# A change to a kernel

A Trainium2 kernel in raw Bass. Each change is traced through the code before it is run; then its result is given, and at the end why.

## The inputs

From the reference program:

~~~python
D_MODEL = 1024
BATCH = 1
SEQ = 2048
DEPTH = 2
DEC_BATCH = 1
DEC_SEQ = 32
PAST_LEN = 1024
CHUNK = 64
N_HEADS = 16
HEAD_DIM = 64
N_KV_HEADS = 4
GQA_GROUP = N_HEADS // N_KV_HEADS
ATTN_WIDTH = N_HEADS * HEAD_DIM
KV_WIDTH = N_KV_HEADS * HEAD_DIM
WINDOW = 128
WINDOW_CHUNKS = WINDOW // CHUNK
POOL_WIDTH = D_MODEL
POOL_WINDOWS = (2, 4, 8, 16)
N_POOL_GROUPS = len(POOL_WINDOWS)
POOL_GROUP_WIDTH = POOL_WIDTH // N_POOL_GROUPS
POOL_HIST = max(POOL_WINDOWS) - 1
N_POOL_LAYERS = (DEPTH + 1) // 2
N_ATTN_LAYERS = DEPTH // 2
NORM_EPS = 1e-6
MASK_VALUE = -1e30
kernel_name = "chunk_streaming_pool_swa_hybrid_step"
_drawn_inputs = setup_inputs
def setup_inputs(seed: int = 0) -> dict:
    key = jax.random.key(seed)
    ks = jax.random.split(key, 18)
    nrm = jax.random.normal
    f32 = jnp.float32
    return {
        "x_prompt": nrm(ks[0], (BATCH, SEQ, D_MODEL), f32),
        "x_sample": nrm(ks[1], (DEC_BATCH, DEC_SEQ, D_MODEL), f32),
        "c_prompt": nrm(ks[2], (BATCH, D_MODEL), f32),
        "c_sample": nrm(ks[3], (DEC_BATCH, D_MODEL), f32),
        "cache_pool": nrm(ks[4], (N_POOL_LAYERS, DEC_BATCH, POOL_HIST, POOL_WIDTH), f32),
        "cache_k": nrm(ks[5], (N_ATTN_LAYERS, DEC_BATCH, min(WINDOW, PAST_LEN), N_KV_HEADS, HEAD_DIM), f32),
        "cache_v": nrm(ks[6], (N_ATTN_LAYERS, DEC_BATCH, min(WINDOW, PAST_LEN), N_KV_HEADS, HEAD_DIM), f32),
        "norm_g": 1.0 + 0.1 * nrm(ks[7], (DEPTH, D_MODEL), f32),
        "ada_w": 0.5 * D_MODEL ** -0.5 * nrm(ks[8], (DEPTH, D_MODEL, 3 * D_MODEL), f32),
        "ada_b": 0.02 * nrm(ks[9], (DEPTH, 3 * D_MODEL), f32),
        "pool_w_in": D_MODEL ** -0.5 * nrm(ks[10], (N_POOL_LAYERS, D_MODEL, 2 * POOL_WIDTH), f32),
        "pool_w_grp": POOL_GROUP_WIDTH ** -0.5 * nrm(ks[11], (N_POOL_LAYERS, N_POOL_GROUPS, POOL_GROUP_WIDTH, POOL_GROUP_WIDTH), f32),
        "pool_scale": 1.0 + 0.1 * nrm(ks[12], (N_POOL_LAYERS, POOL_WIDTH), f32),
        "pool_w_out": POOL_WIDTH ** -0.5 * nrm(ks[13], (N_POOL_LAYERS, POOL_WIDTH, D_MODEL), f32),
        "attn_w_in": D_MODEL ** -0.5 * nrm(ks[14], (N_ATTN_LAYERS, D_MODEL, 2 * ATTN_WIDTH + 2 * KV_WIDTH), f32),
        "attn_sinks": nrm(ks[15], (N_ATTN_LAYERS, N_HEADS), f32),
        "attn_w_out": ATTN_WIDTH ** -0.5 * nrm(ks[16], (N_ATTN_LAYERS, ATTN_WIDTH, D_MODEL), f32),
        "final_g": 1.0 + 0.1 * nrm(ks[17], (D_MODEL,), f32),
    }
def setup_inputs(seed=0):
    import zlib
    import numpy as np
    out = dict(_drawn_inputs(seed))
    spreads = {}
    factors = {'cache_pool': 2.731, 'pool_scale': 3.215, 'attn_sinks': 8.0}
    for name, (base, spread) in spreads.items():
        noise = np.random.default_rng([zlib.crc32(name.encode()), seed]).standard_normal(out[name].shape)
        drawn = base * np.exp(spread * noise) if base else spread * noise
        out[name] = __import__('jax').numpy.asarray(drawn.astype(out[name].dtype))
    for name, factor in factors.items():
        out[name] = (out[name] * factor).astype(out[name].dtype)
    return out
~~~

## The kernel

This version passes the check below. Parts that the changes do not touch are left out, as marked.

~~~python
from contextlib import ExitStack
import concourse.bass as bass
from concourse import mybir
F32 = mybir.dt.float32
F32R = mybir.dt.float32r
I32 = mybir.dt.int32
ALU = mybir.AluOpType
ACT = mybir.ActivationFunctionType
AX_X = mybir.AxisListType.X
P = 128
D_MODEL = 1024
KT = D_MODEL // P
SEQ = 2048
PART = 512
PARTS = SEQ // PART
SAMPLE = 32
COLS = PART + SAMPLE
TILES = PART // P
GROUPS = 4
WINDOWS = (2, 4, 8, 16)
HIST = 16
HEADS = 16
HEAD_DIM = 64
WINDOW = 128
EPS = 1e-6
BIG = 1e33
RING = 4
AHEAD = 2
LANDING = 4
CHUNKS = 3
FORE = 2
EARLY = 24
SHIFT = 2
LOWEST = -3e38
U_PROMPT = 2 * HIST
U_SAMPLE = U_PROMPT + PART + 2 * HIST
U_COLS = U_SAMPLE + SAMPLE
S_COLS = HIST + PART + HIST + SAMPLE
K_CACHE = WINDOW + PART
K_NEW = K_CACHE + WINDOW
K_COLS = K_NEW + SAMPLE
R_ADA_B, R_NORM, R_FINAL, R_POOL, R_C, R_ALL = 0, 48, 64, 72, 80, 96
def slope(h):
    return 2.0 ** (-8.0 * (h + 1) / HEADS)
def spans(c0, w):
    out = []
    if c0 < PART:
        out.append((c0, min(w, PART - c0), 0))
    if c0 + w > PART:
        s = max(c0, PART)
        out.append((s, c0 + w - s, 1))
    return out
class Schedule:
    def __init__(self):
        self.tiles, self.units, self.items, self.steps = [], [], [], []
        self.last_unit = {}
        self.mods = [(0, 1), (0, 0), (0, 2), (1, 1), (1, 0), (1, 2)]
        self.first = 2 * KT
        self.ada_next = 0
        self.splits = 0
        self.stage = 0
        self.rotation, self.last_in = 0, {}
        for p in range(PARTS):
            self.pool(p)
            self.stage += 1
        for p in range(PARTS):
            self.attention(p)
            self.stage += 1
        names = {}
        for j, t in enumerate(self.tiles):
            names.setdefault(t, []).append(j)
        self.home = [names[t][0] for t in self.tiles]
        self.fore = [names[t][0] for t in self.tiles[PARTS * len(names) // 2:]][:EARLY]
        self.kept = [j for j in range(len(self.tiles)) if self.home[j] == j]
        self.steps = [s for s in self.steps if s[0] != "W" or (s[1] < len(self.tiles) and self.home[s[1]] == s[1] and s[1] not in self.fore)]
        load_after = {self.last_unit[j - RING]: j for j in range(RING, len(self.tiles))}
        steps, self.steps = self.steps, []
        for st in steps:
            self.steps.append(st)
            if st[0] == "U" and st[3] == KT and st[1] in load_after:
                self.steps.append(("WL", load_after[st[1]]))
        seen = {}
        for u in self.units:
            for kind in (u["kind"], "proj" if u["kind"] in ("u", "gate", "kv", "q", "agate") else None,
                         "anygate" if u["kind"] in ("gate", "agate") else None):
                if kind:
                    u["nth_" + kind] = seen.get(kind, 0) + 1
                    seen[kind] = seen.get(kind, 0) + 1
    def split_to(self, j):
        while self.splits <= j:
            self.steps.append(("W", self.splits))
            self.splits += 1
    def tile(self, name):
        self.tiles.append(name)
        return len(self.tiles) - 1
    def group(self, p, j, kind, **more):
        made = []
        for b, (c0, w) in enumerate(self.blocks(p)):
            u = len(self.units)
            if kind == "out" and more["layer"] and len(self.opened) in self.extra_banks(p):
                bank = len(self.opened)
            else:
                bank = self.rotation
                self.rotation = (self.rotation + 1) % 3
            if kind == "out" and more["layer"]:
                self.opened.append(u)
            self.units.append(dict(u=u, s=self.stage, p=p, j=j, kind=kind, b=b, c0=c0, w=w, bank=bank, prev=self.last_in.get(bank), **more))
            self.last_in[bank] = u
            made.append(u)
        self.last_unit[j] = made[-1]
        return made
    def project(self, u, k_from=0, k_to=KT, split=None):
        self.steps.append(("U", u, k_from, k_to))
        if k_to == KT and self.units[u]["b"] == 0:
            self.split_to((self.units[u]["j"] if split is None else split) + AHEAD)
    def ada(self, count=1):
        for _ in range(count):
            i = self.ada_next
            self.ada_next += 1
            self.steps.append(("ADA", i))
            if i % KT == KT - 1:
                self.steps.append(("MR", i // KT))
    def early(self, p, n):
        if p:
            i = EARLY // 3 * (p - 1) + n
            self.steps.append(("FW", i))
    def early_out(self, p, n):
        if p:
            i = EARLY // 3 * (p - 1) + n
            self.steps.append(("FS", i))
            if i + FORE < EARLY:
                self.steps.append(("FL", i + FORE))
    def extra_banks(self, p):
        return (3,) if p else (3, 4)
    def blocks(self, p):
        return [(0, COLS // 2), (COLS // 2, COLS // 2)] if p == 0 else [(0, PART)]
    def out_rows(self, p):
        return ([TILES] if p == 0 else []) + list(range(TILES))
    def pool(self, p):
        s = self.steps
        n_tok = TILES + (p == 0)
        if p == 0:
            for t in range(2):
                s.append(("XL", p, t))
            for i in range(self.first):
                self.ada()
                if i == 1:
                    s.append(("HC",))
                if i == KT + 1:
                    s.append(("MT", 0))
                if i % 2 == 0 and i // 2 - 1 in range(n_tok):
                    t = i // 2 - 1
                    s.append(("XT", p, t))
                    s.append(("XS", p, t))
                    if t + 2 < n_tok:
                        s.append(("XL", p, t + 2))
                if i >= self.first - 4:
                    for k in range(2):
                        s.append(("HS", 0, 2 * (i - self.first + 4) + k))
            self.split_to(AHEAD - 1)
            s.append(("MT", 1))
            s.append(("SH", 0))
        opening = [0]
        pending = []
        def emit(us):
            for u in us:
                self.project(u)
                e = [("E1", u)]
                opening[0] += 1
                if p == 0 and opening[0] == 1:
                    s.append(("NA", 0, 0))
                    pending.extend(e)
                    continue
                if p == 0 and opening[0] == 2:
                    s.append(("NB", 0))
                    s.extend(pending)
                if p and opening[0] == 1:
                    s.append(("NA", p - 1, 1))
                s.extend(e)
        if p == 1:
            for i in range(FORE):
                s.append(("FL", i))
        for g in range(GROUPS):
            for i in range(2):
                emit(self.group(p, self.tile(("pin", 2 * g + i)), "u", n=2 * g + i, g=g, i=i))
                if i == 0:
                    self.early(p, 2 * g)
                else:
# ... lines 189 to 196 left out
            for i in range(2):
                us = self.group(p, self.tile(("pin", KT + 2 * g + i)), "gate", n=KT + 2 * g + i, g=g, i=i)
# ... lines 199 to 217 left out
            j = self.tile(("grp", g))
# ... lines 219 to 238 left out
    def next_attention(self, p):
        heads = [("HS", PARTS + p, k) for k in range(KT)]
        return [[("XA", p)]], {3: heads[:2], 4: heads[2:4], 5: heads[4:6] + [("DG", p)], 6: heads[6:] + [("NB", PARTS + p)]}
    def out_units(self, name, layer, p, plan, behind):
        s = self.steps
        order, made = [], []
        def finish(u, k_from=0):
            self.project(u, k_from)
            s.append(("E1", u))
            if layer == 0 and self.units[u]["b"] == len(self.blocks(p)) - 1:
                if made:
                    s.append(("XM", p, made[-1]))
                made.append(self.units[u]["n"])
        top = 3 + len(self.extra_banks(p)) if layer else 3
        for n in range(KT):
            j = self.tile((name, n))
# ... lines 255 to 278 left out
    def attention(self, p):
        s = self.steps
        self.opened = []
        kinds = [(0, 1), (2, 3)] + ([(4,)] if p == 0 else [])
        queue, to_norm = [None, None, None], []
# ... lines 284 to 287 left out
        def item(g, hp, tiles):
            a = len(self.items)
            self.items.append(dict(a=a, p=p, g=g, hp=hp, tiles=tiles, sample=tiles == (4,)))
            return a
# ... lines 292 to 295 left out
                if self.items[a]["tiles"][0] == 0 and (self.items[a]["g"], self.items[a]["hp"]) != (0, 0):
# ... lines 297 to 319 left out
        for g in range(GROUPS):
            n = 2 * KT + 5 * g
            for what, tile, kind, ks, more in (
# ... lines 323 to 329 left out
                us = self.group(p, self.tile(tile), kind, **more)
# ... lines 331 to 355 left out
def trunk_kernel(nc, I, O):
    sched = Schedule()
    tiles, units, items, steps = sched.tiles, sched.units, sched.items, sched.steps
    with ExitStack() as ctx:
        def sb(name, shape, dt=F32):
            return ctx.enter_context(nc.sbuf_tensor(name, shape, dt))
        def ps(name, shape):
            return ctx.enter_context(nc.psum_tensor(name, shape, F32))
        def sem(name):
            return ctx.enter_context(nc.semaphore(name))
        x_even, x_odd = sb("x_even", [P, KT, COLS]), sb("x_odd", [P, KT, PART])
        h_all_hi = sb("h_all_hi", [P, KT, SHIFT + COLS], F32R)
        h_all_lo = sb("h_all_lo", [P, KT, SHIFT + COLS], F32R)
        y_hi, y_lo = sb("y_hi", [P, KT, COLS], F32R), sb("y_lo", [P, KT, COLS], F32R)
        w_hi = sb("w_hi", [P, RING, KT * P], F32R)
        with nc.sbuf_tensor("w_raw", [P, RING, KT * P], F32) as w_raw:
            pass
        w_lo = sb("w_lo", [P, RING, KT * P], F32R)
        x_in = x_odd[:, 0:4, :].rearrange("p (a b) c -> p a (b c)", a=2)
        x_spare = x_odd[:, 4:8, :].rearrange("p (a b) c -> p a (b c)", a=2)
        work = sb("work", [P, 2, 4 * 256])
        q_st = sb("q_st", [P, 4, COLS], F32R)
        with nc.sbuf_tensor("chunks", [P, CHUNKS, 1024], F32) as chunks:
            with nc.sbuf_tensor("fore_raw", [P, FORE, 1024], F32) as fore_raw, nc.sbuf_tensor("fore_hi", [P, FORE, 1024], F32R) as fore_hi:
# ... lines 380 to 385 left out
        silu_g = sb("silu_g", [P, 2, COLS])
# ... lines 387 to 416 left out
        h_hi, h_lo = h_all_hi[:, :, SHIFT:], h_all_lo[:, :, SHIFT:]
        og = acc[:, 0:256]
        bias_flat = bias[:, :, :].rearrange("p a b -> p (a b)")
        hist_rows, mod_rows = bias_flat[0:HIST - 1, :], bias_flat[:, 0:512]
        offsets = kv_t[:, 0:2 * WINDOW]
        landing = [x_spare[:, 0, :], x_spare[:, 1, :], work[:, 0, :], work[:, 1, :]] + [chunks[:, i, :] for i in range(CHUNKS)]
        c_pairs = c_s[:, :].rearrange("p (v k) -> p k v", v=2)
        h_half = sq[0:HEAD_DIM, 0:PART]
        ps_u = [ps(f"ps_u{i}", [P, 512]) for i in range(3)]
        ps_s, ps_t, ps_o = ps("ps_s", [P, 2, 512]), ps("ps_t", [P, 2, 512]), ps("ps_o", [P, 512])
        s_flat = ps_s[:, :, :].rearrange("p a b -> p (a b)")
        t_flat = ps_t[:, :, :].rearrange("p a b -> p (a b)")
        mod_bank = [ps_u[0][:, :], ps_u[2][:, :]] + [ps_s[:, m % 2, :] for m in range(2, 6)]
        mod_turn = [ps_u[0] if m == 0 else ps_o for m in range(6)]
        const_loaded = sem("const_loaded")
        pool_const, dve_const = sem("pool_const"), sem("dve_const")
# ... lines 433 to 438 left out
        mod_rows_ready, mod_turned, shift_ready = sem("mod_rows_ready"), sem("mod_turned"), sem("shift_ready")
        w_kept = [sem(f"w_kept{i}") for i in range(RING)]
        w_fetched = [sem(f"w_fetched{i}") for i in range(RING)]
        w_hi_ready, w_lo_ready, ada_done = sem("w_hi_ready"), sem("w_lo_ready"), sem("ada_done")
        prm_turned, prm_ready, c_tanh, c_ready, mod_ready = (
            sem("prm_turned"), sem("prm_ready"), sem("c_tanh"), sem("c_ready"), sem("mod_ready"))
        x_loaded = [sem("x_loaded0"), sem("x_loaded1")]
        x_turned, x_put_act, x_put_dve, x_squared = sem("x_turned"), sem("x_put_act"), sem("x_put_dve"), sem("x_squared")
        h_hi_ready, h_lo_ready = sem("h_hi_ready"), sem("h_lo_ready")
        ssum_done, var_ready, rstd_ready, diag_ready, rstd_spread, rb_ready = (
            sem("ssum_done"), sem("var_ready"), sem("rstd_ready"), sem("diag_ready"), sem("rstd_spread"), sem("rb_ready"))
        unit_done, scaled, biased, tanh_ready, gate_ready = (
            sem("unit_done"), sem("scaled"), sem("biased"), sem("tanh_ready"), sem("gate_ready"))
# ... lines 452 to 471 left out
        w_hi_dram = nc.dram_tensor("w_hi_kept", (len(kept), P, KT * P), F32, kind="Internal").ap()
        w_lo_dram = nc.dram_tensor("w_lo_kept", (len(kept), P, KT * P), F32, kind="Internal").ap()
        x_mid = nc.dram_tensor("x_mid", (PARTS, P, KT, COLS), F32, kind="Internal").ap()
        def own(j):
            return home[j] == j and j not in fore
        def splits(j):
            return sum(1 for i in kept if i <= j and own(i))
        def keeps(j):
            return sum(1 for i in kept if i <= j and i % RING == j % RING and own(i))
        def fore_done(eng):
            for i in range(FORE):
                eng.wait_ge(fore_kept[i], 32 * sum(1 for n in range(EARLY) if n % FORE == i))
            eng.wait_ge(ada_done, KT * len(sched.mods))
        def fetches(j):
            return sum(1 for i in range(j + 1) if i % RING == j % RING and not own(i))
        def tile_used(eng, j):
            eng.wait_ge(unit_done, sched.last_unit[j] + 1)
        first = sched.first
        mod_at = {m: i + 1 for i, m in enumerate(sched.mods)}
        def ada_slot(i):
            return (i % LANDING, i // LANDING + 1) if i < first else (LANDING + (i - first) % CHUNKS, (i - first) // CHUNKS + 1)
        def bank_of(u):
            return ps_u[u["bank"]][:, shifts(u):512] if u["bank"] < 3 else ps_s[:, u["bank"] - 3, :]
        def shifts(u):
            return SHIFT if u["p"] == 0 and u["b"] == 0 and u["kind"] in ("u", "gate", "kv", "q", "agate") else 0
# ... lines 497 to 502 left out
        def x_of(p):
            return x_odd if p % 2 else x_even
        def x_halves(p, t):
            if p:
                return ("act", "dve")
            return ("act", "act") if t % 2 == 0 else ("dve", "dve")
# ... lines 509 to 517 left out
        def ft_bank(p, t):
            return "s" if ft_nth[(p, t)] == 0 or (p == PARTS - 1 and ft_nth[(p, t)] % 2 == 0) else "t"
# ... lines 520 to 526 left out
        def nat_free(eng, key):
            before = sum(nat_size[k] for k in nat_order[:nat_order.index(key)])
            if before:
                eng.wait_ge(nat_stored, before)
        def rows_stored(eng, i, n):
            count = len([m for m in range(n) if m % 4 == i])
            if count:
                eng.wait_ge(y_stored[i], 16 * count)
        norm_order = [s[1:] for s in steps if s[0] == "NA"]
        def norms(p, r):
            return norm_order.index((p, r)) + 1
        def summed(p, r):
            return p + 1 if r == 1 else PARTS + p + 1
        def x_row(p, t):
            return x_in if p == 0 else work
        def part_stored(eng, p):
            for i in range(4):
                rows_stored(eng, i, ft_at[(p, TILES - 1)] + 1)
        def out_row(p, t):
            if t == TILES:
                return silu_g[:, :, :].rearrange("p a c -> p (a c)")[:, 0:D_MODEL].rearrange("p (k c) -> p k c", k=KT)
            return x_of(p)[:, :, t * P:(t + 1) * P]
        def z_buf(u):
            return sq if u["m"] else acc
        def cols(p):
            return COLS if p == 0 else PART
        def tok_span(t):
            return (COLS - P, P - SAMPLE) if t == TILES else (t * P, 0)
        def x_banks(p, t):
            return (ps_t[:, 0, :], ps_t[:, 1, :]) if t % 2 else (ps_s[:, 0, :], ps_s[:, 1, :])
        def item_blocks(it):
            out = []
            for n, t in enumerate(it["tiles"]):
                for e in range(2):
                    out.append((2 * n + e, t, e, WINDOW if (it["p"] == 0 and t == 0) else 0))
            return out
        def score_block(it, at, k0):
            c = at // 2 * 256
            return ps_s[:, at % 2, c:c + WINDOW + SAMPLE] if it["sample"] else ps_s[:, at % 2, c + k0:c + 256]
        def span_of(it):
            if it["sample"]:
                return 0, 4 * SAMPLE
            return (256 if (it["p"] == 0 and it["tiles"][0] == 0) else 0), 1024
# ... lines 570 to 575 left out
        def _(sp):
# ... lines 577 to 594 left out
            def load_tile(j):
                t = tiles[j]
                if j >= RING:
                    tile_used(sp, j - RING)
                    if own(j - RING):
                        sp.wait_ge(w_kept[j % RING], 32 * keeps(j - RING))
                load_raw(t, w_raw[:, j % RING, :], raw_loaded[j % RING])
            def keep_tile(j):
                sp.wait_ge(w_hi_ready, splits(j))
                sp.wait_ge(w_lo_ready, splits(j))
                n, i = width[j], kept.index(j)
                sp.dma_start(w_hi_dram[i, :, 0:n], w_hi[:, j % RING, 0:n].bitcast(F32)).then_inc(w_kept[j % RING], 16)
                sp.dma_start(w_lo_dram[i, :, 0:n], w_lo[:, j % RING, 0:n].bitcast(F32)).then_inc(w_kept[j % RING], 16)
            def fetch_tile(j):
                i, n = kept.index(home[j]), width[j]
                tile_used(sp, j - RING)
                if home[j] in fore:
                    f = fore.index(home[j])
                    sp.wait_ge(fore_kept[f % FORE], 32 * (f // FORE + 1))
                else:
                    sp.wait_ge(w_kept[home[j] % RING], 32 * keeps(home[j]))
                if own(j - RING):
                    sp.wait_ge(w_kept[j % RING], 32 * keeps(j - RING))
                sp.dma_start(w_hi[:, j % RING, 0:n].bitcast(F32), w_hi_dram[i, :, 0:n]).then_inc(w_fetched[j % RING], 16)
                sp.dma_start(w_lo[:, j % RING, 0:n].bitcast(F32), w_lo_dram[i, :, 0:n]).then_inc(w_fetched[j % RING], 16)
            def load_ada(i):
                l, what = sched.mods[i // KT]
                half, pair = divmod(i % KT, 4)
                slot, nth = ada_slot(i)
                if i >= first + CHUNKS:
                    sp.wait_ge(ada_done, i - CHUNKS + 1)
                elif LANDING <= i < first:
                    sp.wait_ge(ada_done, i - LANDING + 1)
                at = what * D_MODEL + half * 512
                sp.dma_start(landing[slot].rearrange("p (k n) -> p k n", k=2),
                             I["ada_w"][l].rearrange("(k p) n -> p k n", p=P)[:, 2 * pair:2 * pair + 2, at:at + 512]).then_inc(ada_loaded[slot], 16)
            for name, at in (("ada_b", R_ADA_B), ("norm_g", R_NORM), ("final_g", R_FINAL), ("pool_scale", R_POOL),
                             ("c_prompt", R_C), ("c_sample", R_C + KT)):
                a = I[name] if name != "final_g" else I[name].rearrange("(o n) -> o n", o=1)
                rows = a.rearrange("l (k p) -> (l k) p", p=P)
                sp.dma_start(prm_rows[at:at + rows.shape[0], :], rows).then_inc(prm_loaded, 16)
            for i in range(LANDING):
                load_ada(i)
            sp.dma_start(hist_rows, I["cache_pool"][0, 0]).then_inc(const_loaded, 16)
            sp.dma_start(sinks[:, :], I["attn_sinks"].to_broadcast([P, HEADS])).then_inc(const_loaded, 16)
            sp.dma_start(kv_cache[:, :, 0:64], I["cache_k"][0, 0]).then_inc(const_loaded, 16)
            sp.dma_start(kv_cache[:, :, 64:128], I["cache_v"][0, 0]).then_inc(const_loaded, 16)
            sp.dma_start(O[6][0, 0, 0:WINDOW - SAMPLE], I["cache_k"][0, 0, SAMPLE:WINDOW]).then_inc(cache_copied, 16)
            sp.dma_start(O[7][0, 0, 0:WINDOW - SAMPLE], I["cache_v"][0, 0, SAMPLE:WINDOW]).then_inc(cache_copied, 16)
            for st in steps:
                if st[0] == "ADA":
                    i = st[1]
                    if i < first - LANDING:
                        load_ada(i + LANDING)
                    elif i < first:
                        load_tile(i - first + LANDING)
                        if i == first - 1:
                            for n in range(CHUNKS - 1):
                                load_ada(first + n)
                    elif i + CHUNKS - 1 < KT * len(sched.mods):
                        load_ada(i + CHUNKS - 1)
                elif st[0] == "W":
# ... lines 657 to 691 left out
                elif st[0] == "XL":
# ... lines 693 to 696 left out
                    elif n >= 2:
                        sp.wait_ge(x_squared, n - 1)
                        sp.wait_ge(x_turned, n - 1)
                    if t == TILES:
                        sp.dma_start(x_in[P - SAMPLE:P, n % 2, :], I["x_sample"][0]).then_inc(x_loaded[n % 2], 16)
                    else:
                        r0 = p * PART + t * P
                        sp.dma_start(x_row(p, t)[:, n % 2, 0:D_MODEL], I["x_prompt"][0, r0:r0 + P, :]).then_inc(x_loaded[n % 2], 16)
                elif st[0] == "PS":
                    p = st[1]
                    out = O[5] if p == 0 else O[2]
# ... lines 708 to 736 left out
        def _(pe):
            free = {"s": [], "t": [], "o": []}
            def claim(bank, *readers):
                for s, v in free[bank]:
                    pe.wait_ge(s, v)
                free[bank] = list(readers)
            def split_product(out, pairs, first=True, final=True):
                n = 3 * len(pairs) + (not final)
                i = 0 if first else 1
                n += i
                for whi, wlo, xhi, xlo in pairs:
                    for w, x in ((whi, xhi), (whi, xlo), (wlo, xhi)):
                        last = nc.tensor.matmul(out, w, x, start=(i == 0), stop=(i == n - 1))
                        i += 1
                return last
# ... lines 752 to 757 left out
            for st in steps:
                kind = st[0]
                if kind == "HC":
                    pe.wait_ge(const_loaded, 4 * 16)
                    claim("s", (prm_ready, 2))
                    for k in range(KT):
                        last = nc.tensor.transpose(s_flat[:, k * HIST:k * HIST + HIST - 1], hist_rows[:, k * P:(k + 1) * P],
                                                   ident[0:HIST - 1, 0:HIST - 1])
                    last.then_inc(prm_turned, 1)
                elif kind == "ADA":
                    i = st[1]
                    m, half, pair = i // KT, i % KT // 4, i % 4
                    if m >= 2 and i % KT == 0:
                        claim("s", (mod_rows_ready, m + 1))
                    slot, nth = ada_slot(i)
                    pe.wait_ge(ada_loaded[slot], 16 * nth)
                    for j in range(4):
# ... lines 775 to 779 left out
                elif kind == "MT":
                    m = st[1]
                    if m >= 1:
                        claim("o", (mod_ready, m + 1))
                    pe.wait_ge(mod_rows_ready, m + 1)
                    for k in range(KT):
                        half, c, at = k // 4, k % 4 // 2, k % 2 * P
# ... lines 787 to 789 left out
                elif kind == "XT":
                    _, p, t = st
                    n = xt_at[(p, t)]
                    pe.wait_ge(x_loaded[n % 2], 16 * (n // 2 + 1))
                    _, r0 = tok_span(t)
                    readers = {"act": (x_put_act, xt_act[(p, t)]), "dve": (x_put_dve, xt_dve[(p, t)])}
                    claim("ts"[t % 2 == 0], *[readers[e] for e in sorted(set(x_halves(p, t)))])
                    halves = x_banks(p, t)
                    for k in range(KT):
                        last = nc.tensor.transpose(halves[k // 4][:, k % 4 * P:(k % 4 + 1) * P - r0], x_row(p, t)[r0:P, n % 2, k * P:(k + 1) * P],
                                                   ident[r0:P, r0:P])
                    last.then_inc(x_turned, 1)
                elif kind == "NA" and st[2] > 0:
# ... lines 803 to 811 left out
                elif kind == "NB":
                    stage = st[1]
                    claim("t", (rb_ready, stage + 1))
                    pe.wait_ge(diag_ready, stage + 1)
                    last = nc.tensor.matmul(ps_t[:, 0, :], ones[:, :], flat[:, 0:PART], start=True, stop=True)
                    if stage % PARTS == 0:
# ... lines 818 to 820 left out
                elif kind == "U":
                    u, k_from, k_to = units[st[1]], st[2], st[3]
                    p, j, c0, w = u["p"], u["j"], u["c0"], u["w"]
                    if u["u"] == 0:
                        pe.wait_ge(mod_ready, 1)
                    if u["u"] in (1, 2):
                        pe.wait_ge(mod_rows_ready, u["u"])
                    if u["bank"] >= 3:
                        if k_from == 0 and u["bank"] == 3:
                            claim("s", *[(x_new, x["nth_out"]) for x in units if x["s"] == u["s"] and x["bank"] >= 3])
                    elif u["prev"] is not None:
                        v = units[u["prev"]]
                        if v["kind"] in ("u", "kv"):
                            pe.wait_ge(biased, v["nth_proj"])
                        elif v["kind"] in ("gate", "agate"):
                            pe.wait_ge(gate_ready, v["nth_anygate"])
# ... lines 837 to 959 left out
                        for n, t in enumerate(it["tiles"]):
# ... lines 961 to 980 left out
        def _(dve):
            n_chain = [0]
            def link(ins):
                n_chain[0] += 1
                ins.then_inc(dve_chain, 1)
                dve.wait_ge(dve_chain, n_chain[0])
            V = nc.vector
# ... lines 988 to 1228 left out
                    nb = 2 * len(it["tiles"])
# ... lines 1230 to 1253 left out
                    nb = 2 * len(it["tiles"])
# ... lines 1255 to 1277 left out
                    nt = len(it["tiles"])
# ... lines 1279 to 1296 left out
        def _(act):
            A = nc.scalar.activation
# ... lines 1299 to 1302 left out
            for st in steps:
# ... lines 1304 to 1312 left out
                elif kind == "MR":
                    m = st[1]
                    act.wait_ge(ada_done, KT * (m + 1))
                    if m:
                        act.wait_ge(mod_turned, m)
                    else:
                        act.wait_ge(prm_turned, 2)
                    A(mod_rows, mod_bank[m], ACT.Copy).then_inc(mod_rows_ready, 1)
                elif kind == "XT":
                    _, p, t = st
# ... lines 1323 to 1325 left out
                    if "act" in x_halves(p, t):
                        if p == 1:
                            act.wait_ge(ada_done, first)
                        elif p:
                            act.wait_ge(mid_stored[p % 2], 16 * KT)
# ... lines 1331 to 1335 left out
                elif kind == "XS":
                    _, p, t = st
                    n = xt_at[(p, t)]
                    _, r0 = tok_span(t)
                    act.wait_ge(x_loaded[n % 2], 16 * (n // 2 + 1))
                    if n == 0:
                        act.wait_ge(dve_const, 1)
                    if p and t == 0:
# ... lines 1344 to 1346 left out
                        act.wait_ge(x_turned, n + 1)
                    if p and n > xt_at[(1, 0)]:
                        act.wait_ge(x_squared, n)
                    row = x_row(p, t)[r0:P, n % 2, 0:D_MODEL]
                    A(bias_flat if p else row, row, ACT.Square, accum_out=ss[r0:P, t:t + 1]).then_inc(x_squared, 1)
                elif kind == "HS":
                    _, stage, k = st
# ... lines 1354 to 1366 left out
                elif kind == "NB":
                    stage = st[1]
                    act.wait_ge(rstd_spread, stage + 1)
                    if stage:
                        act.wait_ge(scaled, max(u["nth_proj"] for u in units if "nth_proj" in u and u["s"] < stage))
                    last = A(rstd_b[:, 0:PART], ps_t[:, 0, :], ACT.Copy)
                    if stage % PARTS == 0:
                        last = A(rstd_b[:, PART:COLS], ps_t[:, 1, 0:SAMPLE], ACT.Copy)
                    last.then_inc(rb_ready, 1)
                elif kind == "E1":
                    u = units[st[1]]
                    p, c0, w, k = u["p"], u["c0"], u["w"], u["kind"]
                    bank = bank_of(u)
                    if k in ("u", "gate", "kv", "q", "agate"):
                        act.wait_ge(scaled, u["nth_proj"])
                        if k == "kv":
                            n = GROUPS * p + u["g"]
                            if n and u["b"] == 0:
                                act.wait_ge(v_turned, n)
# ... lines 1386 to 1406 left out
                        if k in ("gate", "agate"):
                            act.wait_ge(biased, u["nth_proj"])
                            if k == "gate":
                                n = 8 * p + 2 * u["g"] + u["i"]
                                before = [x for x in units if x["kind"] == "z" and 8 * x["p"] + x["n"] < n - 1 + 0 and x["u"] < u["u"]]
                                if before:
                                    act.wait_ge(y_ready, before[-1]["nth_z"])
# ... lines 1414 to 1496 left out
                    nb = 2 * len(it["tiles"])
# ... lines 1498 to 1526 left out
                    nt = len(it["tiles"])
# ... lines 1528 to 1541 left out
        def _(pool):
            G = nc.gpsimd
# ... lines 1544 to 1608 left out
                    nt = len(it["tiles"])
# ... lines 1610 to 1627 left out
                    for n, t in enumerate(it["tiles"]):
# ... lines 1629 to 1636 left out
_INS = ['x_prompt', 'x_sample', 'c_prompt', 'c_sample', 'cache_pool', 'cache_k', 'cache_v', 'norm_g', 'ada_w', 'ada_b',
        'pool_w_in', 'pool_w_grp', 'pool_scale', 'pool_w_out', 'attn_w_in', 'attn_sinks', 'attn_w_out', 'final_g']
_KV = (1, 1, WINDOW, 4, HEAD_DIM)
_OUTS = [(1, SEQ, D_MODEL), (1, SAMPLE, D_MODEL), (1, 1, HIST - 1, D_MODEL), _KV, _KV, (1, 1, HIST - 1, D_MODEL), _KV, _KV]
def kernel(**inputs):
# ... lines 1642 to 1646 left out
    for name in _INS:
        a = _np.ascontiguousarray(inputs[name])
        arrays[f"in_{name}_dram"] = a
        ins[name] = nc.dram_tensor(f"in_{name}_dram", a.shape, mybir.dt.from_np(a.dtype), kind="ExternalInput").ap()
    outs = [nc.dram_tensor(f"out_{i}_dram", shape, F32, kind="ExternalOutput").ap() for i, shape in enumerate(_OUTS)]
# ... lines 1652 to 1655 left out
~~~

## The check

Each version is built for the chip and then run in the instruction-level simulator with its race detector on. The run must end, and the outputs must be finite and agree with the reference within bounds. A version can fail by a data race, a semaphore race, a deadlock, NaN or inf, wrong values, a read of memory that it has not written, or a refusal by the build. The simulator fills memory that was never written with NaN and refuses most reads of bytes that still belong to an earlier tile.

## Change 1, to the kernel above

~~~diff
--- before.py
+++ after.py
@@ -26,7 +26,7 @@
 BIG = 1e33
 RING = 4
 AHEAD = 2
-LANDING = 4
+LANDING = 8
 CHUNKS = 3
 FORE = 2
 EARLY = 24
@@ -53,7 +53,7 @@
 class Schedule:
     def __init__(self):
         self.tiles, self.units, self.items, self.steps = [], [], [], []
-        self.last_unit = {}
+        self.first_unit, self.last_unit = {}, {}
         self.mods = [(0, 1), (0, 0), (0, 2), (1, 1), (1, 0), (1, 2)]
         self.first = 2 * KT
         self.ada_next = 0
@@ -94,21 +94,22 @@
         self.tiles.append(name)
         return len(self.tiles) - 1
     def group(self, p, j, kind, **more):
-        made = []
-        for b, (c0, w) in enumerate(self.blocks(p)):
-            u = len(self.units)
-            if kind == "out" and more["layer"] and len(self.opened) in self.extra_banks(p):
-                bank = len(self.opened)
-            else:
-                bank = self.rotation
-                self.rotation = (self.rotation + 1) % 3
-            if kind == "out" and more["layer"]:
-                self.opened.append(u)
-            self.units.append(dict(u=u, s=self.stage, p=p, j=j, kind=kind, b=b, c0=c0, w=w, bank=bank, prev=self.last_in.get(bank), **more))
-            self.last_in[bank] = u
-            made.append(u)
-        self.last_unit[j] = made[-1]
-        return made
+        return [self.unit(p, j, kind, b, **more) for b in range(len(self.blocks(p)))]
+    def unit(self, p, j, kind, b, **more):
+        c0, w = self.blocks(p)[b]
+        u = len(self.units)
+        if kind == "out" and more["layer"] and len(self.opened) in self.extra_banks(p):
+            bank = len(self.opened)
+        else:
+            bank = self.rotation
+            self.rotation = (self.rotation + 1) % 3
+        if kind == "out" and more["layer"]:
+            self.opened.append(u)
+        self.units.append(dict(u=u, s=self.stage, p=p, j=j, kind=kind, b=b, c0=c0, w=w, bank=bank, prev=self.last_in.get(bank), **more))
+        self.last_in[bank] = u
+        self.first_unit.setdefault(j, u)
+        self.last_unit[j] = u
+        return u
     def project(self, u, k_from=0, k_to=KT, split=None):
         self.steps.append(("U", u, k_from, k_to))
         if k_to == KT and self.units[u]["b"] == 0:
@@ -139,50 +140,41 @@
     def pool(self, p):
         s = self.steps
         n_tok = TILES + (p == 0)
+        opened = []
         if p == 0:
-            for t in range(2):
-                s.append(("XL", p, t))
-            for i in range(self.first):
-                self.ada()
-                if i == 1:
-                    s.append(("HC",))
-                if i == KT + 1:
+            self.ada(KT)
+            for t in range(n_tok):
+                s.extend([("XT", 0, t), ("XS", 0, t)])
+                if t == 1:
                     s.append(("MT", 0))
-                if i % 2 == 0 and i // 2 - 1 in range(n_tok):
-                    t = i // 2 - 1
-                    s.append(("XT", p, t))
-                    s.append(("XS", p, t))
-                    if t + 2 < n_tok:
-                        s.append(("XL", p, t + 2))
-                if i >= self.first - 4:
-                    for k in range(2):
-                        s.append(("HS", 0, 2 * (i - self.first + 4) + k))
-            self.split_to(AHEAD - 1)
-            s.append(("MT", 1))
-            s.append(("SH", 0))
-        opening = [0]
-        pending = []
+            s.extend([("HS", 0, k) for k in range(4)])
+            self.split_to(0)
+            s.extend([("HS", 0, k) for k in range(4, KT)])
+            self.split_to(1)
+            s.append(("NA", 0, 0))
+            tiles = [self.tile(("pin", i)) for i in range(2)]
+            late = [self.unit(0, tiles[i], "u", 1, n=i, g=0, i=i) for i in range(2)]
+            for i in range(2):
+                s.append(("U", late[i], 0, KT))
+                if i == 0:
+                    s.append(("NB", 0))
+                self.ada(KT // 2)
+            s.extend([("MT", 1), ("SH", 0), ("HC",)])
+            opened = [[self.unit(0, tiles[i], "u", 0, n=i, g=0, i=i)] for i in range(2)]
         def emit(us):
             for u in us:
                 self.project(u)
-                e = [("E1", u)]
-                opening[0] += 1
-                if p == 0 and opening[0] == 1:
-                    s.append(("NA", 0, 0))
-                    pending.extend(e)
-                    continue
-                if p == 0 and opening[0] == 2:
-                    s.append(("NB", 0))
-                    s.extend(pending)
-                if p and opening[0] == 1:
+                if opened and u == opened[0][0]:
+                    s.extend([("E1", x) for x in late])
+                if p and self.units[u]["n"] == 0:
                     s.append(("NA", p - 1, 1))
-                s.extend(e)
+                s.append(("E1", u))
         if p == 1:
             for i in range(FORE):
                 s.append(("FL", i))
         for g in range(GROUPS):
             for i in range(2):
-                emit(self.group(p, self.tile(("pin", 2 * g + i)), "u", n=2 * g + i, g=g, i=i))
+                emit(opened[i] if g == 0 and opened else self.group(p, self.tile(("pin", 2 * g + i)), "u", n=2 * g + i, g=g, i=i))
                 if i == 0:
                     self.early(p, 2 * g)
                 else:
@@ -366,13 +358,14 @@
         x_even, x_odd = sb("x_even", [P, KT, COLS]), sb("x_odd", [P, KT, PART])
         h_all_hi = sb("h_all_hi", [P, KT, SHIFT + COLS], F32R)
         h_all_lo = sb("h_all_lo", [P, KT, SHIFT + COLS], F32R)
+        with nc.sbuf_tensor("opening", [P, LANDING, 1024], F32) as opening:
+            pass
         y_hi, y_lo = sb("y_hi", [P, KT, COLS], F32R), sb("y_lo", [P, KT, COLS], F32R)
         w_hi = sb("w_hi", [P, RING, KT * P], F32R)
         with nc.sbuf_tensor("w_raw", [P, RING, KT * P], F32) as w_raw:
             pass
         w_lo = sb("w_lo", [P, RING, KT * P], F32R)
-        x_in = x_odd[:, 0:4, :].rearrange("p (a b) c -> p a (b c)", a=2)
-        x_spare = x_odd[:, 4:8, :].rearrange("p (a b) c -> p a (b c)", a=2)
+        x_in = x_odd[:, :, :].rearrange("p (a b) c -> p a (b c)", a=4)
         work = sb("work", [P, 2, 4 * 256])
         q_st = sb("q_st", [P, 4, COLS], F32R)
         with nc.sbuf_tensor("chunks", [P, CHUNKS, 1024], F32) as chunks:
@@ -417,16 +410,17 @@
         h_hi, h_lo = h_all_hi[:, :, SHIFT:], h_all_lo[:, :, SHIFT:]
         og = acc[:, 0:256]
         bias_flat = bias[:, :, :].rearrange("p a b -> p (a b)")
-        hist_rows, mod_rows = bias_flat[0:HIST - 1, :], bias_flat[:, 0:512]
+        silu_flat = silu_g[:, :, :].rearrange("p a c -> p (a c)")[:, 0:D_MODEL]
+        hist_rows, mod_rows = silu_flat[0:HIST - 1, :], bias_flat[:, 0:512]
         offsets = kv_t[:, 0:2 * WINDOW]
-        landing = [x_spare[:, 0, :], x_spare[:, 1, :], work[:, 0, :], work[:, 1, :]] + [chunks[:, i, :] for i in range(CHUNKS)]
+        landing = [opening[:, i, :] for i in range(LANDING)] + [chunks[:, i, :] for i in range(CHUNKS)]
         c_pairs = c_s[:, :].rearrange("p (v k) -> p k v", v=2)
         h_half = sq[0:HEAD_DIM, 0:PART]
         ps_u = [ps(f"ps_u{i}", [P, 512]) for i in range(3)]
         ps_s, ps_t, ps_o = ps("ps_s", [P, 2, 512]), ps("ps_t", [P, 2, 512]), ps("ps_o", [P, 512])
         s_flat = ps_s[:, :, :].rearrange("p a b -> p (a b)")
         t_flat = ps_t[:, :, :].rearrange("p a b -> p (a b)")
-        mod_bank = [ps_u[0][:, :], ps_u[2][:, :]] + [ps_s[:, m % 2, :] for m in range(2, 6)]
+        mod_bank = [ps_u[0][:, :], ps_o[:, :]] + [ps_s[:, m % 2, :] for m in range(2, 6)]
         mod_turn = [ps_u[0] if m == 0 else ps_o for m in range(6)]
         const_loaded = sem("const_loaded")
         pool_const, dve_const = sem("pool_const"), sem("dve_const")
@@ -442,7 +436,7 @@
         w_hi_ready, w_lo_ready, ada_done = sem("w_hi_ready"), sem("w_lo_ready"), sem("ada_done")
         prm_turned, prm_ready, c_tanh, c_ready, mod_ready = (
             sem("prm_turned"), sem("prm_ready"), sem("c_tanh"), sem("c_ready"), sem("mod_ready"))
-        x_loaded = [sem("x_loaded0"), sem("x_loaded1")]
+        x_first, x_loaded = [sem(f"x_first{t}") for t in range(TILES + 1)], [sem("x_loaded0"), sem("x_loaded1")]
         x_turned, x_put_act, x_put_dve, x_squared = sem("x_turned"), sem("x_put_act"), sem("x_put_dve"), sem("x_squared")
         h_hi_ready, h_lo_ready = sem("h_hi_ready"), sem("h_lo_ready")
         ssum_done, var_ready, rstd_ready, diag_ready, rstd_spread, rb_ready = (
@@ -538,7 +532,14 @@
         def summed(p, r):
             return p + 1 if r == 1 else PARTS + p + 1
         def x_row(p, t):
-            return x_in if p == 0 else work
+            if p:
+                return work[:, t % 2, :]
+            return silu_flat if t == TILES else x_in[:, t, :]
+        def x_landed(eng, p, t):
+            if p:
+                eng.wait_ge(x_loaded[t % 2], 16 * (2 * (p - 1) + t // 2 + 1))
+            else:
+                eng.wait_ge(x_first[t], 16)
         def part_stored(eng, p):
             for i in range(4):
                 rows_stored(eng, i, ft_at[(p, TILES - 1)] + 1)
@@ -633,24 +634,30 @@
                 a = I[name] if name != "final_g" else I[name].rearrange("(o n) -> o n", o=1)
                 rows = a.rearrange("l (k p) -> (l k) p", p=P)
                 sp.dma_start(prm_rows[at:at + rows.shape[0], :], rows).then_inc(prm_loaded, 16)
-            for i in range(LANDING):
+            for i in range(KT):
                 load_ada(i)
+            for t in range(TILES):
+                sp.dma_start(x_row(0, t), I["x_prompt"][0, t * P:(t + 1) * P, :]).then_inc(x_first[t], 16)
+            sp.dma_start(x_row(0, TILES)[P - SAMPLE:P, :], I["x_sample"][0]).then_inc(x_first[TILES], 16)
+            for j in range(2):
+                load_tile(j)
+            for i in range(KT, first):
+                load_ada(i)
+            for j in range(2, RING):
+                load_tile(j)
             sp.dma_start(hist_rows, I["cache_pool"][0, 0]).then_inc(const_loaded, 16)
             sp.dma_start(sinks[:, :], I["attn_sinks"].to_broadcast([P, HEADS])).then_inc(const_loaded, 16)
             sp.dma_start(kv_cache[:, :, 0:64], I["cache_k"][0, 0]).then_inc(const_loaded, 16)
             sp.dma_start(kv_cache[:, :, 64:128], I["cache_v"][0, 0]).then_inc(const_loaded, 16)
             sp.dma_start(O[6][0, 0, 0:WINDOW - SAMPLE], I["cache_k"][0, 0, SAMPLE:WINDOW]).then_inc(cache_copied, 16)
             sp.dma_start(O[7][0, 0, 0:WINDOW - SAMPLE], I["cache_v"][0, 0, SAMPLE:WINDOW]).then_inc(cache_copied, 16)
+            for n in range(CHUNKS - 1):
+                load_ada(first + n)
             for st in steps:
                 if st[0] == "ADA":
                     i = st[1]
-                    if i < first - LANDING:
-                        load_ada(i + LANDING)
-                    elif i < first:
-                        load_tile(i - first + LANDING)
-                        if i == first - 1:
-                            for n in range(CHUNKS - 1):
-                                load_ada(first + n)
+                    if i < first:
+                        pass
                     elif i + CHUNKS - 1 < KT * len(sched.mods):
                         load_ada(i + CHUNKS - 1)
                 elif st[0] == "W":
@@ -697,11 +704,8 @@
                     elif n >= 2:
                         sp.wait_ge(x_squared, n - 1)
                         sp.wait_ge(x_turned, n - 1)
-                    if t == TILES:
-                        sp.dma_start(x_in[P - SAMPLE:P, n % 2, :], I["x_sample"][0]).then_inc(x_loaded[n % 2], 16)
-                    else:
-                        r0 = p * PART + t * P
-                        sp.dma_start(x_row(p, t)[:, n % 2, 0:D_MODEL], I["x_prompt"][0, r0:r0 + P, :]).then_inc(x_loaded[n % 2], 16)
+                    r0 = p * PART + t * P
+                    sp.dma_start(x_row(p, t), I["x_prompt"][0, r0:r0 + P, :]).then_inc(x_loaded[t % 2], 16)
                 elif st[0] == "PS":
                     p = st[1]
                     out = O[5] if p == 0 else O[2]
@@ -767,8 +771,8 @@
                 elif kind == "ADA":
                     i = st[1]
                     m, half, pair = i // KT, i % KT // 4, i % 4
-                    if m >= 2 and i % KT == 0:
-                        claim("s", (mod_rows_ready, m + 1))
+                    if m and i % KT == 0:
+                        claim("o" if m == 1 else "s", (mod_rows_ready, m + 1))
                     slot, nth = ada_slot(i)
                     pe.wait_ge(ada_loaded[slot], 16 * nth)
                     for j in range(4):
@@ -790,13 +794,13 @@
                 elif kind == "XT":
                     _, p, t = st
                     n = xt_at[(p, t)]
-                    pe.wait_ge(x_loaded[n % 2], 16 * (n // 2 + 1))
+                    x_landed(pe, p, t)
                     _, r0 = tok_span(t)
                     readers = {"act": (x_put_act, xt_act[(p, t)]), "dve": (x_put_dve, xt_dve[(p, t)])}
                     claim("ts"[t % 2 == 0], *[readers[e] for e in sorted(set(x_halves(p, t)))])
                     halves = x_banks(p, t)
                     for k in range(KT):
-                        last = nc.tensor.transpose(halves[k // 4][:, k % 4 * P:(k % 4 + 1) * P - r0], x_row(p, t)[r0:P, n % 2, k * P:(k + 1) * P],
+                        last = nc.tensor.transpose(halves[k // 4][:, k % 4 * P:(k % 4 + 1) * P - r0], x_row(p, t)[r0:P, k * P:(k + 1) * P],
                                                    ident[r0:P, r0:P])
                     last.then_inc(x_turned, 1)
                 elif kind == "NA" and st[2] > 0:
@@ -823,8 +827,6 @@
                     p, j, c0, w = u["p"], u["j"], u["c0"], u["w"]
                     if u["u"] == 0:
                         pe.wait_ge(mod_ready, 1)
-                    if u["u"] in (1, 2):
-                        pe.wait_ge(mod_rows_ready, u["u"])
                     if u["bank"] >= 3:
                         if k_from == 0 and u["bank"] == 3:
                             claim("s", *[(x_new, x["nth_out"]) for x in units if x["s"] == u["s"] and x["bank"] >= 3])
@@ -1315,8 +1317,6 @@
                     act.wait_ge(ada_done, KT * (m + 1))
                     if m:
                         act.wait_ge(mod_turned, m)
-                    else:
-                        act.wait_ge(prm_turned, 2)
                     A(mod_rows, mod_bank[m], ACT.Copy).then_inc(mod_rows_ready, 1)
                 elif kind == "XT":
                     _, p, t = st
@@ -1337,7 +1337,7 @@
                     _, p, t = st
                     n = xt_at[(p, t)]
                     _, r0 = tok_span(t)
-                    act.wait_ge(x_loaded[n % 2], 16 * (n // 2 + 1))
+                    x_landed(act, p, t)
                     if n == 0:
                         act.wait_ge(dve_const, 1)
                     if p and t == 0:
@@ -1347,7 +1347,7 @@
                         act.wait_ge(x_turned, n + 1)
                     if p and n > xt_at[(1, 0)]:
                         act.wait_ge(x_squared, n)
-                    row = x_row(p, t)[r0:P, n % 2, 0:D_MODEL]
+                    row = x_row(p, t)[r0:P, 0:D_MODEL]
                     A(bias_flat if p else row, row, ACT.Square, accum_out=ss[r0:P, t:t + 1]).then_inc(x_squared, 1)
                 elif kind == "HS":
                     _, stage, k = st
@@ -1379,6 +1379,8 @@
                     bank = bank_of(u)
                     if k in ("u", "gate", "kv", "q", "agate"):
                         act.wait_ge(scaled, u["nth_proj"])
+                        if p == 0 and u["b"] and sched.first_unit[u["j"]] == u["u"]:
+                            act.wait_ge(scaled, units[sched.last_unit[u["j"]]]["nth_proj"])
                         if k == "kv":
                             n = GROUPS * p + u["g"]
                             if n and u["b"] == 0:
@@ -1407,6 +1409,8 @@
                         if k in ("gate", "agate"):
                             act.wait_ge(biased, u["nth_proj"])
                             if k == "gate":
+                                if p == 0 and u["n"] == KT:
+                                    act.wait_ge(prm_turned, 2)
                                 n = 8 * p + 2 * u["g"] + u["i"]
                                 before = [x for x in units if x["kind"] == "z" and 8 * x["p"] + x["n"] < n - 1 + 0 and x["u"] < u["u"]]
                                 if before:
~~~

### Trace

1. The hunks, in order.
- `LANDING = 8`: ada slots 0..7, then chunk slots 8..10.
- `first_unit` added; `group` is split into `unit`, which still sets bank, `prev` and `last_unit`.
- `pool(0)`: all of mod 0 first, five XT/XS pairs, HS, splits, NA, two b=1 units with NB and ADA 8..11 between them and ADA 12..15 after the second, then MT 1, SH, HC, then the b=0 units.
- `opening` [P, 8, 1024] is placed where `y_hi`/`y_lo` follow; `x_in` covers all of `x_odd`; `hist_rows` and the sample rows move to `silu_g`; `mod_bank[1]` becomes `ps_o`.
- New semaphores `x_first[0..4]`; `x_loaded` now counts only p >= 1.
- SP prologue reordered. PE claims "o" for mod 1 and drops `mod_rows_ready` on units 1 and 2. ACT drops `prm_turned` at MR 0, and adds a `scaled` wait and a `prm_turned` wait.

2. Space and aliasing. `opening` takes 8*1024*4 = 32768 bytes. `y_hi` and `y_lo` take 8*544*4 = 17408 each, 34816 together, so `opening` lies inside them and adds no peak. `x_in` has 4 rows of 2*512 = 1024 floats, exactly `x_odd`. Could a y write meet a pending ada read? Products that fill y come from units after ADA 15 on PE. The Trainium skill's TensorE page says matmuls start and complete in program order, so a completed later unit implies ADA 15 has read its slot.

3. Ada loads. `load_ada(0..7)` wait for nothing. `load_ada(8)` reaches `elif LANDING <= i < first` and waits `ada_done >= 1`; `load_ada(15)` waits for 8. PE runs ADA 0..7 with threshold 16 and ADA 8..15 with 32. The second increment for a slot is issued only after its first load was consumed, so 32 cannot be met by mixed partial counts. Chunk loads 16 and 17 go to slots 8 and 9; ADA 16 issues load 18 and ADA 17 issues load 19, which waits `ada_done >= 17`. That agrees with slot 8 being reused by i = 19.

4. SP order. The four constant loads now follow loads that wait for `ada_done` up to 8. The printed consumer is HC, `pe.wait_ge(const_loaded, 4 * 16)`, which now comes after ADA 15. No printed line needs the constants before ADA 7. The compute-engine prologues are omitted.

5. x loads. For p = 0 each row has its own semaphore and waits for 16. For p = 1, t = 0 and t = 2 use `x_loaded[0]` with 16*(0+0+1) = 16 and 16*(0+1+1) = 32; p = 2, t = 0 gives 48; p = 3, t = 3 uses `x_loaded[1]` with 16*(4+1+1) = 96, the sixth load on it. The slot is t%2 on both sides. For p = 1, t = 2, n = 7 and XL waits `x_squared >= 6`, which covers n = 5, the earlier user of slot 0.

6. `silu_g`. The sample DMA touches partitions 96..127 and the history DMA partitions 0..14, so they are disjoint. The sample row is read by XT and squared in place by ACT. The gate path later overwrites row 0, and `act.wait_ge(prm_turned, 2)` precedes the printed gate continuation. If an omitted gate line writes earlier, its `scaled` wait already implies a PE unit after HC, and HC's transposes completed before that unit. The history read closes either way.

7. Is `mod_rows` still protected? MR 0 dropped the wait that guarded `hist_rows` in the same `bias_flat`; the history is no longer there. MR 1 waits `mod_turned >= 1`. That closes the dropped wait.

8. PSUM. ADA 0..7 fill `ps_u[0]`; MR 0 copies it, and MT 0 turns into `ps_u[0]`. Unit 0 waits `mod_ready >= 1` before writing bank 0. Unit 1 uses bank 1 and unit 2 bank 2, both without `prev`, so neither needs the removed wait: mod 1 no longer uses `ps_u[2]`. ADA 8 claims "o" with reader `mod_rows_ready >= 2`; MT 1's claim waits for that before overwriting `ps_o` and leaves `mod_ready >= 2`. ADA 16 claims "s" after HC, hence waits `prm_ready >= 2`. XT uses "s" and "t", and NB claims "t", waiting for the last x_put readers. No printed pair shares a bank unordered.

9. Unit numbering. late0 = u 0, late1 = u 1, opened0 = u 2, opened1 = u 3, with banks 0, 1, 2, 0. `nth_proj` = 1, 2, 3, 4. PE order U 0, U 1, U 2, U 3 agrees with `unit_done` thresholds. The E1 order is late0, late1, opened0, opened1, so `scaled` counts in the same order. `last_unit[0] = 2` and `last_unit[1] = 3`, so ring reloads happen after the b=0 units. The tiles are created once, because the conditional avoids a second `self.tile`.

10. Does the added `scaled` wait cycle? ACT at late0 waits `scaled >= 3`; PE reaches U 2 without any E1. late0 then raises `biased` to 1. ACT at late1 waits `scaled >= 4`, which needs U 3. U 3 uses bank 0 with `prev` = 0 and waits `biased >= 1`, already met. The PE part closes.

11. Among the emitted steps are, in this order, U 2, W 2, E1 0, E1 1, E1 2, U 3, W 3, E1 3. ACT stands at E1 1 until the scale in E1 3. If the scaling engine's W 3 needed something from ACT's W 3, a cycle would arise. The engines that run W are in omitted lines, so nothing printed establishes that link; `w_hi_ready` and `w_lo_ready` are printed only with SP as waiter. Raw tile 3 was loaded in the prologue, so SP does not hold W 3. This remains the riskiest progress point.

12. Shift and h. SH follows MT 1, and only b = 0 units of p = 0 have `shifts(u)` = 2, so the b = 1 units need no shift columns. The PE waits for `h_hi_ready` and `shift_ready` inside U are omitted. For the bias obtained through the shift columns, late units on ACT wait until their own tile's b = 0 unit is scaled, 3 and 4. That matches the dependency.

13. Later parts. `if p and self.units[u]["n"] == 0` fires once for each p >= 1, before E1, where `opening[0] == 1` fired earlier. `opened` is empty for p >= 1, so `emit` takes the ordinary group.

14. Weighing. Printed counts, banks, aliases and semaphore targets agree. The riskiest new access is the late unit's E1, which waits ahead of its own count; it is closed on the PE side by `biased >= 1` for bank 0. The residual risk is a hang through omitted W, prologue or U waits. The forecast is a pass, with deadlock as the main alternative.

Verdict before the run: it passes the check (chance of passing: 64 in 100).

### Result

The version passed the check. It also gave the right result on a Trainium2 chip.

## Why change 1 passed

A near version failed with a data race:

~~~text
RaceCondition: Single-core race (core 0)
WRITE(work) without proper synchronization with prior op WRITE(work) that updates ada_loaded8 to 16, but this WRITE only waited on ada_loaded8 >= 0. The prior op is SDMA packets on HWDGE queue of SP (qSPDynamicHW) engines 0,1,2,3,4,5,6,7,8,9,10,11,12,13,14,15 (#21 on engine 0).
Prior Instruction I-73 :  SP DMACopy out=[dt.float32@work_set:[[2048, 128], [512, 2], [1, 512]]] in=[dt.float32@in_ada_w_dram_set:[[3072, 128], [393216, 2], [1, 512]]] queue=qSPDynamicHW mode=Copy oob_is_err=True cce_op=AluOpType.bypass single_packet=False ant_dge_precooked=True  update:S[ada_loaded8]+=16
[cut]
~~~

From that version to this one:

~~~diff
--- before.py
+++ after.py
@@ -27,5 +27,5 @@
 RING = 4
 AHEAD = 2
-LANDING = 10
+LANDING = 8
 CHUNKS = 3
 FORE = 2
@@ -359,5 +359,5 @@
         h_all_hi = sb("h_all_hi", [P, KT, SHIFT + COLS], F32R)
         h_all_lo = sb("h_all_lo", [P, KT, SHIFT + COLS], F32R)
-        with nc.sbuf_tensor("opening", [P, KT, 1024], F32) as opening:
+        with nc.sbuf_tensor("opening", [P, LANDING, 1024], F32) as opening:
             pass
         y_hi, y_lo = sb("y_hi", [P, KT, COLS], F32R), sb("y_lo", [P, KT, COLS], F32R)
@@ -414,5 +414,5 @@
         hist_rows, mod_rows = silu_flat[0:HIST - 1, :], bias_flat[:, 0:512]
         offsets = kv_t[:, 0:2 * WINDOW]
-        landing = [opening[:, i, :] for i in range(KT)] + [work[:, 0, :], work[:, 1, :]] + [chunks[:, i, :] for i in range(CHUNKS)]
+        landing = [opening[:, i, :] for i in range(LANDING)] + [chunks[:, i, :] for i in range(CHUNKS)]
         c_pairs = c_s[:, :].rearrange("p (v k) -> p k v", v=2)
         h_half = sq[0:HEAD_DIM, 0:PART]
~~~

The easiest place to break is where the opening `ada_w` loads land. The step list now puts `XT`, `XS`, `HS`, `NA` and one projection before ADA 8, and a second projection before ADA 12, so the loads for ADA 8 to 15 can be in flight while other work proceeds. In the near version `LANDING = 10` put i = 8 and 9 in `work[:, 0, :]` and `work[:, 1, :]`, with no `ada_done` wait. The message names the load that updates `ada_loaded8` and a later WRITE to `work` that only waited on `ada_loaded8 >= 0`. Its writer is cut; likely it is opening work moved ahead of ADA 8.

The rule, from the message, is that a write and a DMA that writes the same bytes must be ordered, one behind the other's completion.

This version's `landing = [opening[:, i, :] for i in range(LANDING)] + ...` removes `work` altogether. Loads 8 to 15 reuse slots 0 to 7 behind `sp.wait_ge(ada_done, i - LANDING + 1)`, thresholds 1 to 8. `opening` takes 32768 bytes per partition under `y_hi` and `y_lo`, 34816 bytes together. The writers of `y_hi` and `y_lo` are in left-out lines, but every `E1` step comes after ADA 15 in the step list.

The original kernel also landed in `work`, as slots 2 and 3, but its step list placed all sixteen ADA steps before `HS` finished, `NA` and the first unit.

The trace in hindsight. The forecast was right. Steps 2 and 3 decided it: the bytes of `opening`, and the `ada_done` thresholds for slot reuse. The trace never asked why `work` left `landing`, nor which engine writes `work` during the opening, so the risk shown by the near run was closed only by implication.

Steps 4, 6, 11 and 12 leaned on left-out prologue, gate, `W` and `U` lines; step 2 leaned on unseen writers of `y_hi` and `y_lo`. The pass settles step 11's doubt, a cycle through `W` 3, and the late units' `scaled` waits of 3 and 4: neither hangs.

To carry over. When a reorder lets compute run before staged DMA loads are consumed, check every other writer of each landing buffer against that load's completion, as well as the reuse of the slot by later loads.
